# A change to a kernel

A Trainium2 kernel in raw Bass. Each change is traced through the code before it is run; then its result is given, and at the end why.

## The inputs

From the reference program:

~~~python
D_MODEL = 1024
BATCH = 1
SEQ = 512
DEPTH = 1
MEM_LEN = 256
ATTN_HEADS = 16
ATTN_KV_HEADS = 4
HEAD_DIM = 64
WINDOW = 128
BLOCK = 128
SSD_EXPAND = 2
D_INNER = SSD_EXPAND * D_MODEL
SSD_HEAD_DIM = 64
SSD_HEADS = D_INNER // SSD_HEAD_DIM
SSD_GROUPS = 8
D_STATE = 128
CONV_K = 5
CHUNK = 128
X_HEADS = 4
X_HEAD_DIM = 128
D_FF = 4 * D_MODEL
EPS = 1e-6
Q_W = ATTN_HEADS * HEAD_DIM
KV_W = ATTN_KV_HEADS * HEAD_DIM
BC_W = SSD_GROUPS * D_STATE
XBC_W = D_INNER + 2 * BC_W
DT_W = 2 * SSD_HEADS
GATE_W = 2 * D_MODEL
OFF_K = Q_W
OFF_V = OFF_K + KV_W
OFF_Z = OFF_V + KV_W
OFF_XBC = OFF_Z + D_INNER
OFF_DT = OFF_XBC + XBC_W
OFF_GATE = OFF_DT + DT_W
D_IN_PROJ = OFF_GATE + GATE_W
CHUNK_2 = 64
ROPE_THETA = 10000.0
A_HEADS = 8
A_DK = 64
A_DV = 64
CONV_K_2 = 4
B_HEADS = 8
B_KV_HEADS = 2
B_HD = 64
IDX_HEADS = 8
IDX_HD = 64
TOPK_MAX = 256
N_GROUPS = 4
EXPERTS_PER_GROUP = 4
N_EXPERTS = N_GROUPS * EXPERTS_PER_GROUP
TOPK_IN_GROUP = 2
D_EXPERT = 256
A_QK_W = A_HEADS * A_DK
def setup_inputs(seed=0):
    out = dict(first_inputs(seed))
    for name, value in second_inputs(seed + 1).items():
        if name != "x":
            out[name + "_2"] = value
    return out
def setup_inputs(seed=0):
    import zlib
    import numpy as np
    out = dict(_drawn_inputs(seed))
    spreads = {}
    factors = {'attn_sink': 7.432,
     'conv_b': 2.708,
     'd_skip': 3.666,
     'norm_cross': 5.583,
     'norm_mem': 5.48,
     'b_gate_2': 5.098,
     'a_norm_g_2': 3.445,
     'b_router_group_2': 27.217,
     'b_router_expert_2': 12.046,
     'final_norm_g_2': 8.0,
     'norm_ffn': 3.907,
     'norm2_g_2': 3.138}
    for name, (base, spread) in spreads.items():
        noise = np.random.default_rng([zlib.crc32(name.encode()), seed]).standard_normal(out[name].shape)
        drawn = base * np.exp(spread * noise) if base else spread * noise
        out[name] = jnp.asarray(drawn.astype(out[name].dtype))
    for name, factor in factors.items():
        out[name] = (out[name] * factor).astype(out[name].dtype)
    return out
~~~

## The kernel

This version passes the check below. Parts that the changes do not touch are left out, as marked.

~~~python
from contextlib import ExitStack
import numpy as np
import concourse.bass as bass
from concourse import mybir
ALU = mybir.AluOpType
ACT = mybir.ActivationFunctionType
F32 = mybir.dt.float32
I32 = mybir.dt.int32
F32R = mybir.dt.float32r
AX = mybir.AxisListType
P = 128
T = 512
NT = T // P
D = 1024
DC = D // P
# ... lines 16 to 22 left out
GH = SSD_HEADS // GROUPS
# ... lines 24 to 37 left out
EXPERTS, EG, DE = 16, 4, 256
# ... lines 39 to 46 left out
class Pair:
    def __init__(self, tensor):
        self.hi, self.lo = tensor[:, 0], tensor[:, 1]
    def shaped(self, chunks, n):
        part = Pair.__new__(Pair)
        part.hi, part.lo = (t.rearrange("p a b -> p (a b)")[:, 0:chunks * n].rearrange("p (a b) -> p a b", a=chunks)
                            for t in (self.hi, self.lo))
        return part
class Core:
    def __init__(self, nc, ctx):
        self.nc, self.ctx = nc, ctx
        self.ps = ctx.enter_context(nc.psum_tensor("ps", [P, 8, BANK], F32))
        self.ring = ctx.enter_context(nc.sbuf_tensor("ring", [P, 2, 4096], F32))
        self.ring_rounded = nc.alloc_sbuf_tensor_at("ring_rounded", [P, 2, 4096], F32R, offset=nc.sbuf_base - 4 * 8192)
        self.arena_size = 44800
        self.arena = ctx.enter_context(nc.sbuf_tensor("arena", [P, self.arena_size], F32))
# ... lines 63 to 99 left out
        for at in (hi_at, lo_at):
# ... lines 101 to 133 left out
    def __init__(self, kind, weights, act, kc, cols, slots, store, on="act", nt=T, needs=False, source=None,
                 follow=None, with_last=False, fresh=None, then=None, early=False):
        self.kind, self.weights, self.act, self.kc, self.cols = kind, weights, act, kc, cols
# ... lines 137 to 144 left out
        self.sem, self.base = sem, base
    def at(self, n):
        return self.sem, self.base + n
class Beside:
    def __init__(self, steps, costs=None, at=None, **engines):
        self.steps, self.engines, self.at = steps, engines, at
# ... lines 151 to 163 left out
class Project:
    SLOT = 2048
    RAW = 4
    def __init__(self, core, jobs, repeat=1, start=None, params=None, lead=None, beside=None, between_loads=None,
                 banks=4, rests="dve"):
        self.BANKS, self.rests = banks, rests
        self.core, self.repeat, self.pair, self.start = core, repeat, core.weights, start
# ... lines 171 to 176 left out
        chunks = follows = 0
# ... lines 178 to 197 left out
        self.count, self.chunks, self.follows = count, chunks, follows
# ... lines 199 to 223 left out
    def raw(self, k):
        par = k % self.RAW
        half = self.core.ring[:, par // 2, :]
        return half[:, (par % 2) * self.SLOT:(par % 2 + 1) * self.SLOT]
    def sync(self, sp):
        core = self.core
# ... lines 230 to 262 left out
        core, n = self.core, self.width(k)
# ... lines 264 to 266 left out
    def split_lo(self, eng, k, r):
        core, n = self.core, self.width(k)
        eng.wait_ge(core.hi_made, self.slot0 + k + 1 + r * self.n)
        eng.tensor_tensor(self.pair.lo[:, self.home(k), 0:n], self.raw(k)[:, 0:n],
                          self.pair.hi[:, self.home(k), 0:n].bitcast(F32), ALU.subtract).then_inc(core.split, 1)
# ... lines 272 to 278 left out
    def start_hi(self, act):
        if self.start:
            pair, source, kc, gain = self.start
            for c in range(kc):
                act.activation(pair.hi[:, c, :], source[:, c, :], ACT.Copy, scale=gain[:, c:c + 1]).then_inc(self.core.pair_hi, 1)
    def start_lo(self, dve):
        if self.start:
            pair, source, kc, gain = self.start
# ... lines 287 to 298 left out
    def source_lo(self, dve, k, r):
        if k < self.n and self.plan[k]["source"]:
            step = self.plan[k]
            j = step["j"]
            for c in range(j.kc):
                dve.wait_ge(self.core.pair_hi, self.chunk0 + step["chunks"] + c + 1 + r * self.chunks)
                dve.tensor_tensor(j.act.lo[:, c, 0:j.nt], j.source[:, c, 0:j.nt],
                                  j.act.hi[:, c, 0:j.nt].bitcast(F32), ALU.subtract).then_inc(self.core.pair_made, 1)
    def multiply(self, pe, k, r):
        core, nc = self.core, self.core.nc
# ... lines 309 to 315 left out
        for u in range(j.per_slot):
# ... lines 317 to 328 left out
            for c in range(j.kc):
                if step["source"] and u == 0:
                    pe.wait_ge(core.pair_made, self.chunk0 + step["chunks"] + c + 1 + r * self.chunks)
# ... lines 332 to 347 left out
        core, step = self.core, self.plan[k]
# ... lines 349 to 426 left out
class NormedPair:
    def __init__(self, core, src, gain, root, whole, pair, may_write):
        self.core, self.src, self.gain, self.root, self.whole, self.pair = core, src, gain, root, whole, pair
# ... lines 430 to 435 left out
    def scalar(self, act, c):
        if 0 <= c < DC:
            if c == 0:
                act.wait_ge(*self.may_write)
            act.wait_ge(self.core.scaled, self.scaled0 + c + 1)
            act.activation(self.pair.hi[:, c, :], self.whole[:, c, :], ACT.Copy).then_inc(self.core.pair_hi, 1)
    def vector(self, dve, c):
        if 0 <= c < DC:
            dve.scalar_tensor_tensor(out=self.whole[:, c, :], in0=self.src[:, c, :], scalar=self.gain[:, c:c + 1],
                                     in1=self.root.scale, op0=ALU.mult, op1=ALU.mult).then_inc(self.core.scaled, 1)
        if 1 <= c <= DC:
            dve.wait_ge(self.core.pair_hi, self.chunk0 + c)
            dve.tensor_tensor(self.pair.lo[:, c - 1, :], self.whole[:, c - 1, :], self.pair.hi[:, c - 1, :].bitcast(F32),
                              ALU.subtract).then_inc(self.core.pair_made, 1)
class TokenScale:
    def __init__(self, core, src, sq, scale, diag, small):
        self.core, self.src, self.sq, self.scale, self.diag, self.small = core, src, sq, scale, diag, small
# ... lines 453 to 461 left out
        core = self.core
# ... lines 463 to 475 left out
    def vector(self, dve):
        core = self.core
# ... lines 478 to 480 left out
        dve.tensor_scalar(v, core.ps[:, 4, 0:NT], 1.0 / D, EPS, ALU.mult, ALU.add).then_inc(var_ready, 1)
# ... lines 482 to 488 left out
class TokenScaleOfTwo:
    def __init__(self, core, src, sq, moving, scale, diag, one, both, small):
        self.core, self.src, self.sq, self.moving, self.scale, self.diag = core, src, sq, moving, scale, diag
        self.one, self.both, self.small = one, both, small
        self.n_squares, self.n_summed, self.n_var, self.n_root = core.norm_counts(DC, 2, 3, 2)
    def scalar(self, act):
# ... lines 495 to 498 left out
        for n, root in enumerate((self.one, r)):
            act.wait_ge(var_ready, self.n_var + n + 1)
            act.activation(root, v, ACT.Sqrt).then_inc(root_ready, 1)
    def tensor(self, pe, step):
        core = self.core
# ... lines 504 to 516 left out
    def vector(self, dve):
        core = self.core
# ... lines 519 to 522 left out
        dve.tensor_scalar(v, sums[:, :, 0], 1.0 / D, EPS, ALU.mult, ALU.add).then_inc(var_ready, 1)
# ... lines 524 to 527 left out
        dve.scalar_tensor_tensor(out=a, in0=sums[:, :, 1], scalar=1.0 / D, in1=a, op0=ALU.mult, op1=ALU.mult)
# ... lines 529 to 534 left out
        dve.tensor_tensor(self.diag, core.ident.unsqueeze(1).to_broadcast([P, NT, P]),
# ... lines 536 to 550 left out
def mixer_kernel(nc, IN, out, debug):
    with ExitStack() as ctx:
        core = Core(nc, ctx)
        ps = core.ps
        sem = core.semaphore
        core.norm_sems = [core.semaphore(n) for n in ("squares_ready", "squares_summed", "variance_ready", "root_ready")]
        core.scaled, core.scaled_count = core.semaphore("norm_scaled"), 0
        TILES = EXPERTS + 2 * T // P - 1
        normed_rows = nc.dram_tensor("normed_rows", (T, D), F32, kind="Internal").ap()
        expert_results = nc.dram_tensor("expert_results", (TILES * P, D), F32, kind="Internal").ap()
        core.ident = core.take(P)
        core.ones = core.take(P)
        LE, GT, LT, GE = (core.take(P) for _ in range(4))
        PROWS = 3
        rows = core.take(PROWS, P)
        cols = core.take(PROWS * P)
        col = {}
        pieces, at = [], 0
        for name, n in (("norm_mix", 8), ("norm_cross", 8), ("norm_mem", 8), ("norm_ffn", 8), ("norm_final", 8),
# ... lines 570 to 585 left out
        core.top = -(-core.top // 8) * 8
# ... lines 587 to 596 left out
        def stage_load():
            mark = core.top
            xt = core.take(NT, D)
# ... lines 600 to 643 left out
        def turn(src, dst, chunks, nt=T):
# ... lines 645 to 710 left out
        def stage_attention():
# ... lines 712 to 723 left out
            S, PR, PT = 6, 3, 3
# ... lines 725 to 732 left out
            def k_store(eng, i, u, acc, r):
                if u == 0:
                    eng.wait_ge(s_dist, 1)
                for half in range(2):
                    for copy in range(2):
                        ins = eng.tensor_tensor(keys[64 * copy:64 * copy + 64, 2 * u + half, copy, :],
# ... lines 739 to 944 left out
        def stages_ssd(attnT, gate_a):
# ... lines 946 to 979 left out
            def decay_vector(dve, step):
# ... lines 981 to 986 left out
                if step == 1:
# ... lines 988 to 991 left out
                    for d in range(2):
                        for c in range(NT):
                            ins = dve.scalar_tensor_tensor(out=a[:, d, c, :], in0=dt[:, d, c, :], scalar=-1.0,
                                                           in1=alog[:, d, :], op0=ALU.mult, op1=ALU.mult)
                    ins.then_inc(s_a_ready, 1)
# ... lines 997 to 1043 left out
            PAD = TAPS // 2
            up = core.take(4, T + 2 * PAD)
# ... lines 1046 to 1084 left out
            w_hi, w_split = (sem(f"ssd_{n}_then_expert_{later[n]}") for n in ("weights_hi_made", "weights_split"))
# ... lines 1086 to 1140 left out
            def ssd_tensor(pe):
                def features(g, n):
                    bank = BANKS_X[n]
                    pe.wait_ge(w_split, g * 5 + (n + 1))
# ... lines 1145 to 1179 left out
                def front(g, turn_last):
# ... lines 1181 to 1188 left out
                    pe.wait_ge(w_split, g * 5 + 5)
# ... lines 1190 to 1209 left out
                def back(g, between):
# ... lines 1211 to 1243 left out
            def ssd_scalar(act):
# ... lines 1245 to 1257 left out
                def copy_up(g, n):
                    act.wait_ge(u_ready, g * 4 + (n + 1))
                    after(act, conv_ready, g * 4)
                    act.activation(up[:, ORDER[n], PAD:PAD + T], ps[:, BANKS_X[n], :], ACT.Copy).then_inc(u_copied, 1)
# ... lines 1262 to 1277 left out
                def silu_z(g):
                    for t in range(NT):
                        act.wait_ge(z_ready, g * 4 + (t // 2 * 2 + 2))
                        act.activation(zt[:, t, :], ps[:, 4 + t // 2, t % 2 * GW:(t % 2 + 1) * GW],
                                       ACT.Silu).then_inc(z_stored, 1)
# ... lines 1283 to 1291 left out
                def back(g, between, early):
# ... lines 1293 to 1301 left out
                def root(g):
# ... lines 1303 to 1347 left out
            def ssd_vector(dve):
                def weights_lo(g, n):
                    src, hi, lo = weights_of(n)
                    dve.wait_ge(w_hi, g * 5 + (n + 1))
                    dve.tensor_tensor(lo, src, hi.bitcast(F32), ALU.subtract).then_inc(w_split, 1)
# ... lines 1353 to 1355 left out
                def conv(g, n):
# ... lines 1357 to 1360 left out
                    for k in range(1, TAPS):
                        dve.drain()
                        ins = dve.scalar_tensor_tensor(out=cv[:, j, :], in0=up[:, j, k:k + T],
# ... lines 1364 to 1366 left out
                def masks(g):
                    dve.wait_ge(cb_ready, g + 1)
                    for d, mask in enumerate((LE, GE)):
                        ins = dve.tensor_tensor(cb[:, d], ps[:, 3, :].rearrange("p (c n) -> p c n", c=NT),
# ... lines 1371 to 1398 left out
                def back(g, between):
# ... lines 1400 to 1426 left out
                def norm(g):
# ... lines 1428 to 1431 left out
                    for c in range(NT):
                        ins = dve.tensor_scalar(y[:, c, :], y[:, c, :], rr[:, c:c + 1], None, ALU.mult)
# ... lines 1434 to 1457 left out
            def ssd_pool(gp):
                def steps(g, n):
# ... lines 1460 to 1462 left out
                    for part, out in ((a_parts.lo, am[n % 2].lo), (a_parts.hi, am[n % 2].hi)):
                        table = part[:, 0, :].bitcast(F32).rearrange("p (d c h) -> p d c h", d=2, c=NT)
                        ins = gp.tensor_tensor(out.rearrange("p a (r l) -> p (a r) l", r=GH),
# ... lines 1466 to 1469 left out
                def weighted(g, n, t):
                    for c in range(NT):
                        ins = gp.tensor_tensor(heads(xw[:, n, c, :]), heads(xt[:, c, :]), per_head(t, g, n % 2, c), ALU.mult)
                    ins.then_inc(xw_ready, 1)
                def group(g):
# ... lines 1475 to 1484 left out
                    for c in range(NT):
                        ins = gp.tensor_tensor(heads(xd[:, c, :]), heads(xt[:, c, :]),
# ... lines 1487 to 1592 left out
        def stages_cross(memT):
# ... lines 1594 to 1603 left out
            normed = sem("cross_probs_normed")
# ... lines 1605 to 1610 left out
            root = TokenScale(core, xT, sq, *scale_buffers())
# ... lines 1612 to 1693 left out
        def stages_ffn():
            mark = core.top
            up = core.take(4, T)
            upT, hP = core.take_pair(DC, T), core.take_pair(DC, T)
            root = TokenScale(core, xT, hT, *scale_buffers())
# ... lines 1699 to 1728 left out
        def stages_second():
# ... lines 1730 to 1754 left out
            PAD = TAPS_2 - 1
            CV = 8
            up = core.take(12, T + PAD)
# ... lines 1758 to 1792 left out
            roots = TokenScaleOfTwo(core, xT, core.take(DC, T), one_and_gain, core.take(T), core.take(NT, P), final_root,
# ... lines 1794 to 1839 left out
            normed = NormedPair(core, xT, two_gains, roots, hT, hP, (s_x_parked, 32))
# ... lines 1841 to 1862 left out
            def conv_vector(dve, n):
# ... lines 1864 to 1871 left out
                if 2 <= n < 14:
                    c = n - 2
                    dve.wait_ge(s_tap, c + 1)
                    for k in range(1, TAPS_2):
                        ins = dve.scalar_tensor_tensor(out=cv[:, c % CV, :], in0=up[:, c, k:k + T],
# ... lines 1877 to 2023 left out
            LEVELS = 7
# ... lines 2025 to 2134 left out
            def probs_scalar(act, b):
                if b < NB:
# ... lines 2137 to 2141 left out
                    for i, h in enumerate(hs):
                        ins = act.activation(pr[:, b % 3, i * n:(i + 1) * n], s[:, b % 3, i * n:(i + 1) * n], ACT.Exp,
                                             bias=shift[:, t, h:h + 1], accum_out=total[:, t, h:h + 1])
                    ins.then_inc(probs_ready, 1)
# ... lines 2146 to 2153 left out
            def index_tensor(pe, step):
                kind, n, h = table[step] if step < len(table) else (None, 0, 0)
# ... lines 2156 to 2181 left out
            def index_scalar(act, step):
                kind, n, h = table[step] if step < len(table) else (None, 0, 0)
                if kind == "turn":
# ... lines 2185 to 2188 left out
                    if c in (4, 5, 10):
                        dst = ikF if c == 10 else kF[:, c - 4]
                        act.activation(dst[0:64, 0, :], src[0:64, :], ACT.Copy)
                        ins = act.activation(dst[64:128, 1, :], src[64:128, :], ACT.Copy)
                    else:
                        ins = act.activation(qF[:, c, :] if c < 4 else iqF[:, c - 6, :], src, ACT.Copy)
                    ins.then_inc(s_copied2, 1)
# ... lines 2196 to 2210 left out
            def index_vector(dve, step):
                kind, t, h = table[step - 1] if step else (None, 0, 0)
# ... lines 2213 to 2239 left out
                kind, n, h = table[step] if step < len(table) else (None, 0, 0)
# ... lines 2241 to 2372 left out
            S = core.take(4, P)
# ... lines 2374 to 2384 left out
            LAST = LEVELS - 1
# ... lines 2386 to 2395 left out
            def delta_pool(gp):
# ... lines 2397 to 2405 left out
                for c in range(NT):
                    if c + 1 < NT:
                        step_sizes(2 * c + 2)
                    for l in range(1, LEVELS):
                        for h in range(2):
# ... lines 2411 to 2414 left out
                            elif c:
                                gp.wait_ge(y_made, level_count(c - 1, LAST, h))
# ... lines 2417 to 2424 left out
            def delta_tensor(pe):
# ... lines 2426 to 2454 left out
                def level_y(c, l, h):
# ... lines 2456 to 2458 left out
                    else:
                        pe.wait_ge(x_start, 2 * c + h + 1)
                        if c:
                            pe.wait_ge(x_up, level_count(c - 1, LAST, h))
# ... lines 2463 to 2482 left out
                def uw(c):
                    pe.wait_ge(x_up, level_count(c, LAST, 1))
# ... lines 2485 to 2554 left out
            def delta_scalar(act):
# ... lines 2556 to 2562 left out
                def copy_turned(c):
                    for h in range(2):
                        act.wait_ge(n_turned, 2 * c + h + 1)
                        if c >= 2:
                            act.wait_ge(lmasked, level_count(c - 2, LAST, h))
# ... lines 2568 to 2573 left out
                for c in range(NT):
                    for l in range(1, LEVELS):
                        for h in range(2):
# ... lines 2577 to 2579 left out
                            elif c:
                                act.wait_ge(z_made, level_count(c - 1, LAST, h))
# ... lines 2582 to 2600 left out
            def delta_vector(dve):
# ... lines 2602 to 2617 left out
                def start_x(c):
                    dve.drain()
                    for h in range(2):
                        if c >= 2:
                            dve.wait_ge(y_made, level_count(c - 2, LAST, h))
# ... lines 2623 to 2626 left out
                def start_xt(c):
# ... lines 2628 to 2633 left out
                    for h in range(2):
                        dve.tensor_tensor(XT[c % 2][h], over(core.ident), XT[c % 2][h], ALU.subtract).then_inc(x_start, 1)
                def new_values(c):
                    dve.wait_ge(ws_ready, c + 1)
                    dve.tensor_tensor(V, U, scan_bank[0], ALU.subtract).then_inc(v_made, 1)
                def state(c):
# ... lines 2640 to 2647 left out
                    for q, n in of_head:
                        ins = dve.tensor_tensor(S[q, :, n], S[q, :, n], b4(scan_bank[0])[q, :, n], ALU.add)
                    ins.then_inc(state_up, 1)
# ... lines 2651 to 2690 left out
            gated, gate_b = core.take(DC, T), core.take(DC, T)
# ... lines 2692 to 2738 left out
            def back(sp):
# ... lines 2740 to 2800 left out
        def stages_moe():
            LG = EG + EXPERTS
            SPARE = TILES - EXPERTS
            x_tok = core.take(NT, D)
# ... lines 2805 to 2807 left out
            share = core.take(2, NT)
            var_in, root_in, newton_in = (core.take(NT) for _ in range(3))
            slot_i, expert_i = core.take(2, NT).bitcast(I32), core.take(8).bitcast(I32)
            rows_i = core.take(TILES + 1).bitcast(I32)
            mark = core.top
            wP = [core.take_pair(DC, 2 * DE) for _ in range(2)]
# ... lines 2814 to 2817 left out
            of_slot = core.take(2 * NT, P)
            over_edge = core.take(2 * NT, TILES + 1)
            in_tile, row_in_tile = core.take(2 * NT, TILES), core.take(2 * NT, TILES)
# ... lines 2821 to 2823 left out
            core.top = after - 2 * DC * 2 * DE
            gained_x = core.take(DC, T)
            logit = core.take(NT, LG)
            token, edge = core.take(2 * NT), core.take(TILES + 1)
# ... lines 2828 to 2836 left out
            spare_f, slot_f = core.take(SPARE), core.take(2, NT)
            assert core.top <= core.weights_at - 192
            core.top = mark + 2 * 8192
            h_tok = hT.rearrange("p c t -> p (c t)").rearrange("p (t d) -> p t d", t=NT)
            row_raw = [h_tok[:, i, :] for i in range(2)]
            small = xT.rearrange("p c t -> p (c t)")
            silu = [small[:, i * DE:(i + 1) * DE] for i in range(2)]
# ... lines 2844 to 2849 stand in the diff
            squares = core.take(NT, D)
            var, root, newton = (core.take(NT) for _ in range(3))
            core.top = mark
            (in_squares, in_var, in_root, in_scale, gained, gained_turned, weights_scaled, in_scaled) = router_signals
            s_up, s_down, s_router, s_h, s_y, s_back = (
# ... lines 2855 to 2858 left out
            (logits_made, turned, places_made, x_copied, consts, arg_ready, exps, sel_made, sums_made, slots_made, spares_made, w_hi, w_split, rows_turned, rows_hi, rows_split, up_made, silu_made, act_made, act_turned, act_copied, down_made, y_act, y_dve, joined, sq_made, var_made, root_made, normed) = expert_signals
# ... lines 2860 to 2868 left out
            def prefetch(sp):
# ... lines 2870 to 2872 left out
                sp.dma_start(wr[:, :, 0:EG], wg).then_inc(s_router[0], 16)
                sp.dma_start(wr[:, :, EG:LG], we).then_inc(s_router[0], 16)
                sp.dma_start(rb[:, 0:EG], broadcast(IN["b_router_group_2"], EG)).then_inc(s_router[0], 16)
                sp.dma_start(rb[:, EG:LG], broadcast(IN["b_router_expert_2"], EXPERTS)).then_inc(s_router[0], 16)
# ... lines 2877 to 2887 left out
            def sync(sp):
                for t in range(NT):
                    sp.wait_ge(*in_scaled.at(NT + t + 1))
                    sp.dma_start(normed_rows[t * P:(t + 1) * P, :], h_tok[:, t, :]).then_inc(rows_stored, 16)
                sp.wait_ge(*spares_made.at(1))
                spare = [sp.value_load(expert_i[0:1, k:k + 1], min_val=0, max_val=EXPERTS - 1) for k in range(SPARE)]
                which = list(range(EXPERTS)) + spare
                for t in range(-2, TILES + 1):
                    if t >= 1:
# ... lines 2897 to 2905 stand in the diff
                sp.wait_ge(*w_split.at(2 * TILES))
                sp.wait_ge(*up_made.at(TILES))
                sp.dma_start(gain, broadcast(IN["final_norm_g_2"], D)).then_inc(s_router[0], 16)
                for t in range(NT):
                    sp.wait_ge(*normed.at(t + 1))
                    sp.dma_start(out[0, t * P:(t + 1) * P, :], x_tok[:, t, :]).then_inc(s_out, 16)
                sp.wait_ge(s_out, 16 * NT)
            def tensor(pe):
                for n in range(2 * NT):
                    t, half = n // 2, n % 2
                    if n >= 6:
                        pe.wait_ge(*x_copied.at(n - 5))
                    for c in range(4):
                        mm = nc.tensor.transpose(ps[:, 2 + n % 6, c * P:(c + 1) * P],
                                                 xT[:, 4 * half + c, t * P:(t + 1) * P], core.ident)
# ... lines 2921 to 2927 left out
                for n in range(2 * NT):
                    half, t = n // NT, n % NT
                    if t == 0:
                        pe.wait_ge(*gained.at(4 * (half + 1)))
# ... lines 2932 to 2935 left out
                    for c in range(4):
                        mm = nc.tensor.transpose(ps[:, 2 + n % 6, c * P:(c + 1) * P],
                                                 gained_x[:, 4 * half + c, t * P:(t + 1) * P], core.ident)
# ... lines 2939 to 2942 left out
                nc.tensor.matmul(ps[:, 0, 64:128], core.ones, flat, start=True, stop=True).then_inc(sums_made.sem, 1)
                pe.wait_ge(*places_made.at(1))
                for n in range(2 * NT):
                    mm = nc.tensor.matmul(ps[:, 1, 0:TILES], of_slot[:, n, :], row_in_tile[:, n, :], start=n == 0,
                                          stop=n == 2 * NT - 1)
                mm.then_inc(rows_listed, 1)
                def turn_rows(i):
                    pe.wait_ge(s_h[i % 2], 16 * (i // 2 + 1))
                    if i:
                        pe.wait_ge(*rows_split.at(2 * i))
                    else:
                        pe.wait_ge(*slots_made.at(1))
                    for k in range(DC):
                        mm = nc.tensor.transpose(ps[:, k // 4, k % 4 * P:(k % 4 + 1) * P],
# ... lines 2957 to 2972 stand in the diff
                        pe.wait_ge(*act_copied.at(i))
                    for k in range(2):
                        mm = nc.tensor.transpose(ps[:, 4, k * P:(k + 1) * P],
                                                 act[i % 2].rearrange("p (m k) -> p k m", k=2)[:, k, :], core.ident)
                    mm.then_inc(act_turned.sem, 1)
                def down(i):
                    pe.wait_ge(*act_copied.at(i + 1))
                    pe.wait_ge(s_down[i % 2], 16 * (i // 2 + 1))
                    if i:
                        pe.wait_ge(*y_act.at(i))
                        pe.wait_ge(*y_dve.at(i))
                    w = down_raw[i % 2].rearrange("p (k n) -> p k n", k=2)
                    for half in range(2):
                        for k in range(2):
# ... lines 2987 to 3002 stand in the diff
                        a.wait_ge(*up_made.at(i - 1))
                    if i == 1:
                        a.wait_ge(*slots_made.at(1))
                    for j in range(2):
                        n = 2 * (i % 3) + j
                        a.wait_ge(s_up[n], 16 * (i // 3 + 1))
                        a.activation(wP[i % 2].hi[:, :, j * DE:(j + 1) * DE],
                                     up_raw[n].rearrange("p (k n) -> p k n", k=DC), ACT.Copy).then_inc(w_hi.sem, 1)
                def rows_hi_(i):
                    for half in range(2):
                        a.wait_ge(*rows_turned.at(2 * i + half + 1))
                        if i >= 2:
                            a.wait_ge(*up_made.at(i - 1))
                        a.activation(rowsP[i % 2].hi[:, 4 * half:4 * half + 4, :],
                                     ps[:, half, :].rearrange("p (k n) -> p k n", k=4), ACT.Copy).then_inc(rows_hi.sem, 1)
                for n in range(2 * NT):
                    a.wait_ge(*x_copied.at(n + 1))
                    a.activation(squares_in[:, n, :], x_tok[:, n // 2, n % 2 * 512:(n % 2 + 1) * 512], ACT.Square,
# ... lines 3021 to 3028 left out
                a.activation(e4, e4, ACT.Exp)
                a.drain().then_inc(exps.sem, 1)
                a.wait_ge(*in_scale.at(1))
                for n in range(2 * NT):
                    half, t = n // NT, n % NT
# ... lines 3034 to 3039 stand in the diff
                for t in range(TILES + 1):
                    if t:
# ... lines 3042 to 3057 stand in the diff
                    a.wait_ge(*joined.at(t + 1))
                    a.activation(squares[:, t, :], x_tok[:, t, :], ACT.Square, accum_out=var[:, t:t + 1])\
                        .then_inc(sq_made.sem, 1)
                    if t % 2:
                        a.wait_ge(*var_made.at(t // 2 + 1))
                        a.activation(root[:, t - 1:t + 1], var[:, t - 1:t + 1], ACT.Sqrt).then_inc(root_made.sem, 1)
# ... lines 3064 to 3077 left out
            def in_norm(dve):
                dve.wait_ge(s_router[0], 64)
                dve.tensor_tensor(wr, wr, col["norm2_g_2"].unsqueeze(2).to_broadcast([P, DC, LG]), ALU.mult)\
                    .then_inc(weights_scaled.sem, 1)
                for n in range(2 * NT):
                    dve.wait_ge(*turned.at(n + 1))
                    dve.tensor_copy(x_tok[:, n // 2, n % 2 * 512:(n % 2 + 1) * 512], ps[:, 2 + n % 6, :])\
# ... lines 3085 to 3088 left out
                dve.tensor_scalar(var_in, var_in, 1.0 / D, EPS, ALU.mult, ALU.add).then_inc(in_var.sem, 1)
# ... lines 3090 to 3092 left out
            def router(dve):
                dve.wait_ge(*consts.at(1))
# ... lines 3095 to 3114 left out
                dve.wait_ge(*exps.at(1))
# ... lines 3116 to 3148 left out
            def places(dve):
                dve.wait_ge(*sums_made.at(1))
# ... lines 3151 to 3173 left out
                dve.tensor_tensor(b, a, extra, ALU.subtract)
# ... lines 3175 to 3179 left out
                dve.tensor_tensor(slots16, b, base16, ALU.subtract)
# ... lines 3181 to 3193 left out
                for n, chosen in enumerate((first16, second16)):
                    dve.tensor_reduce(slot_f[:, n, :], chosen, AX.X, ALU.add)
                dve.drain()
                slots = slot_f.rearrange("p n t -> p (n t)")
                dve.tensor_tensor(over_edge, slots.unsqueeze(2).to_broadcast([P, 2 * NT, TILES + 1]),
                                  edge.unsqueeze(1).to_broadcast([P, 2 * NT, TILES + 1]), ALU.is_ge)
                dve.drain()
                dve.tensor_reduce(tile_of, over_edge, AX.X, ALU.add)
                dve.tensor_tensor(in_tile, over_edge[:, :, 0:TILES], over_edge[:, :, 1:TILES + 1], ALU.subtract)
                dve.drain()
                dve.scalar_tensor_tensor(out=place_in, in0=tile_of, scalar=-float(P), in1=slots, op0=ALU.mult, op1=ALU.add)
                dve.tensor_tensor(row_in_tile, in_tile, token.unsqueeze(2).to_broadcast([P, 2 * NT, TILES]), ALU.mult)
                dve.drain()
# ... lines 3207 to 3212 stand in the diff
                dve.drain().then_inc(slots_made.sem, 1)
            def vector(dve):
                def weights_lo(i):
                    for j in range(2):
                        n = 2 * (i % 3) + j
                        dve.wait_ge(*w_hi.at(2 * i + j + 1))
                        dve.tensor_tensor(wP[i % 2].lo[:, :, j * DE:(j + 1) * DE],
                                          up_raw[n].rearrange("p (k n) -> p k n", k=DC),
                                          wP[i % 2].hi[:, :, j * DE:(j + 1) * DE].bitcast(F32), ALU.subtract)\
                            .then_inc(w_split.sem, 1)
                def rows_lo(i):
                    for half in range(2):
                        dve.wait_ge(*rows_hi.at(2 * i + half + 1))
                        dve.tensor_tensor(rowsP[i % 2].lo[:, 4 * half:4 * half + 4, :],
                                          ps[:, half, :].rearrange("p (k n) -> p k n", k=4),
                                          rowsP[i % 2].hi[:, 4 * half:4 * half + 4, :].bitcast(F32), ALU.subtract)\
                            .then_inc(rows_split.sem, 1)
                in_norm(dve)
                router(dve)
                places(dve)
# ... lines 3233 to 3279 stand in the diff
                        allow_small_or_imprecise_dtypes=True)
                for j in range(EG):
                    gp.memset(rank[:, j:j + 1], float(EG - j))
                gp.iota(edge, pattern=[[P, TILES + 1]], base=0, channel_multiplier=0, allow_small_or_imprecise_dtypes=True)
# ... lines 3284 to 3289 stand in the diff
                    if i >= 2:
                        gp.wait_ge(*rows_turned.at(2 * (i - 1)))
# ... lines 3292 to 3299 stand in the diff
                                              in_offset=bass.IndirectOffsetOnAxis(ap=slot_i[:, n, t:t + 1], axis=0))\
                            .then_inc(s_back[t], 16)
            def all_loads(sp):
                prefetch(sp)
                sync(sp)
# ... lines 3305 to 3315 left out
        core.top = mark2
# ... lines 3317 to 3319 left out
        core.top = mark2 = core.top - DC * T
# ... lines 3321 to 3326 left out
        core.top = mark2
# ... lines 3328 to 3386 left out
~~~

## The check

Each version is built for the chip and then run in the instruction-level simulator with its race detector on. The run must end, and the outputs must be finite and agree with the reference within bounds. A version can fail by a data race, a semaphore race, a deadlock, NaN or inf, wrong values, a read of memory that it has not written, or a refusal by the build. The simulator fills memory that was never written with NaN and refuses most reads of bytes that still belong to an earlier tile.

## Change 1, to the kernel above

~~~diff
--- before.py
+++ after.py
@@ -2844,6 +2844,11 @@
             act = [small[:, (2 + i) * DE:(3 + i) * DE] for i in range(2)]
             actT = [small[:, (4 + i) * DE:(5 + i) * DE].rearrange("p (k n) -> p k n", k=2) for i in range(2)]
             y = [small[:, (6 + 4 * i) * DE:(10 + 4 * i) * DE] for i in range(2)]
+            last_parts, last_turned, second_diag = (h_tok[:, 2 + i // 2, i % 2 * 512:(i % 2 + 1) * 512]
+                                                    .rearrange("p (t n) -> p t n", t=NT) for i in range(3))
+            last_share = h_tok[:, 3, 512:512 + 2 * NT]
+            LAST = TILES - 1
+            JOIN_BANKS = ((0, 1), (2, 3), (5, 6), (4, 7))
             core.top = mark
             gain = core.take(D)
             back = core.take(2, NT, D)
@@ -2897,9 +2902,11 @@
                         if t + 1 < TILES:
                             sp.wait_ge(*down_made.at(t))
                             load_down(sp, t + 1, which[t + 1])
-                        sp.wait_ge(*y_act.at(t))
-                        sp.wait_ge(*y_dve.at(t))
-                        sp.dma_start(expert_results[(t - 1) * P:t * P, :], y[(t - 1) % 2]).then_inc(s_y[(t - 1) % 2], 16)
+                        if t - 1 < LAST:
+                            sp.wait_ge(*y_act.at(t))
+                            sp.wait_ge(*y_dve.at(t))
+                            sp.dma_start(expert_results[(t - 1) * P:t * P, :], y[(t - 1) % 2])\
+                                .then_inc(s_y[(t - 1) % 2], 16)
                     if 3 <= t + 5 < TILES:
                         sp.wait_ge(*w_split.at(2 * (t + 3)))
                         load_up(sp, t + 5, which[t + 5])
@@ -2957,16 +2964,18 @@
                                                  row_raw[i % 2].rearrange("p (m k) -> p k m", k=DC)[:, k, :], core.ident)
                         if k % 4 == 3:
                             mm.then_inc(rows_turned.sem, 1)
-                def up(i):
-                    pe.wait_ge(*rows_split.at(2 * (i + 1)))
-                    pe.wait_ge(*w_split.at(2 * (i + 1)))
-                    if i >= 2:
-                        pe.wait_ge(*act_made.at(i - 1))
+                def up(i, chunks=range(DC)):
+                    if 0 in chunks:
+                        pe.wait_ge(*rows_split.at(2 * (i + 1)))
+                        pe.wait_ge(*w_split.at(2 * (i + 1)))
+                        if i >= 2:
+                            pe.wait_ge(*act_made.at(i - 1))
                     rows_i, w_i = rowsP[i % 2], wP[i % 2]
-                    for k in range(DC):
+                    for k in chunks:
                         mm = product(nc, ps[:, 2 + i % 2, :], (rows_i.hi[:, k, :], rows_i.lo[:, k, :]),
                                      (w_i.hi[:, k, :], w_i.lo[:, k, :]), start=k == 0, stop=k == DC - 1)
-                    mm.then_inc(up_made.sem, 1)
+                    if DC - 1 in chunks:
+                        mm.then_inc(up_made.sem, 1)
                 def turn_act(i):
                     pe.wait_ge(*act_made.at(i + 1))
                     if i:
@@ -2987,16 +2996,42 @@
                             mm = nc.tensor.matmul(ps[:, 5 + half, :], actT[i % 2][:, k, :],
                                                   w[:, k, half * 512:(half + 1) * 512], start=k == 0, stop=k == 1)
                     mm.then_inc(down_made.sem, 1)
+                def turn_last_parts():
+                    pe.wait_ge(*consts.at(2))
+                    for t in range(NT):
+                        mm = nc.tensor.transpose(ps[:, 7, t * P:(t + 1) * P], last_parts[:, t, :], core.ident)
+                    mm.then_inc(sums_made.sem, 1)
+                def join_rows():
+                    pe.wait_ge(*exps.at(2))
+                    pe.wait_ge(*y_act.at(TILES))
+                    pe.wait_ge(*y_dve.at(TILES))
+                    for t in range(NT):
+                        for half in range(2):
+                            nc.tensor.matmul(ps[:, JOIN_BANKS[t][half], :], last_turned[:, t, :],
+                                             y[LAST % 2][:, half * 512:(half + 1) * 512], start=True, stop=False)
+                        pe.wait_ge(s_back[t], 32)
+                        for half in range(2):
+                            mm = nc.tensor.matmul(ps[:, JOIN_BANKS[t][half], :], second_diag[:, t, :],
+                                                  back[:, 1, t, half * 512:(half + 1) * 512], start=False, stop=True)
+                        mm.then_inc(down_made.sem, 1)
                 turn_rows(0)
-                for t in range(TILES + 1):
-                    if t < TILES:
-                        up(t)
+                for t in range(LAST):
+                    up(t)
                     if t:
                         turn_act(t - 1)
-                    if t + 1 < TILES:
-                        turn_rows(t + 1)
+                    turn_rows(t + 1)
                     if t:
                         down(t - 1)
+                    if t == LAST - 8:
+                        turn_last_parts()
+                up(LAST, range(0, 4))
+                turn_act(LAST - 1)
+                up(LAST, range(4, 6))
+                down(LAST - 1)
+                up(LAST, range(6, DC))
+                turn_act(LAST)
+                down(LAST)
+                join_rows()
             def scalar(a):
                 def weights_hi(i):
                     if i >= 2:
@@ -3034,6 +3069,9 @@
                     a.wait_ge(*gained_turned.at(n + 1))
                     a.activation(h_tok[:, t, half * 512:(half + 1) * 512], ps[:, 2 + n % 6, :], ACT.Copy,
                                  scale=root_in[:, t:t + 1]).then_inc(in_scaled.sem, 1)
+                def gate_hidden(t):
+                    a.wait_ge(*up_made.at(t + 1))
+                    a.activation(silu[t % 2], ps[:, 2 + t % 2, 0:DE], ACT.Silu).then_inc(silu_made.sem, 1)
                 weights_hi(0)
                 rows_hi_(0)
                 weights_hi(1)
@@ -3042,16 +3080,19 @@
                         a.wait_ge(*act_turned.at(t))
                         a.activation(actT[(t - 1) % 2], ps[:, 4, 0:DE].rearrange("p (k n) -> p k n", k=2), ACT.Copy)\
                             .then_inc(act_copied.sem, 1)
-                    if t < TILES:
-                        a.wait_ge(*up_made.at(t + 1))
-                        a.activation(silu[t % 2], ps[:, 2 + t % 2, 0:DE], ACT.Silu).then_inc(silu_made.sem, 1)
-                    if t + 1 < TILES:
+                    if t < LAST:
+                        gate_hidden(t)
                         rows_hi_(t + 1)
                     if t:
                         a.wait_ge(*down_made.at(t))
                         if t >= 3:
                             a.wait_ge(s_y[(t - 1) % 2], 16 * ((t - 1) // 2))
                         a.activation(y[(t - 1) % 2][:, 0:512], ps[:, 5, :], ACT.Copy).then_inc(y_act.sem, 1)
+                    if t == LAST:
+                        gate_hidden(t)
+                    if t == LAST - 7:
+                        a.wait_ge(*sums_made.at(2))
+                        a.activation(last_turned.rearrange("p t n -> p (t n)"), ps[:, 7, :], ACT.Copy).then_inc(exps.sem, 1)
                     if t + 2 < TILES:
                         weights_hi(t + 2)
                 for t in range(NT):
@@ -3207,6 +3248,8 @@
                 dve.tensor_tensor(of_slot, place_in.unsqueeze(2).to_broadcast([P, 2 * NT, P]),
                                   lane.unsqueeze(1).to_broadcast([P, 2 * NT, P]), ALU.is_equal)
                 dve.drain().then_inc(places_made.sem, 1)
+                dve.tensor_scalar(slot_f, slot_f, LAST * P - 1.0, None, ALU.min)
+                dve.drain()
                 dve.tensor_copy(slot_i, slot_f)
                 dve.wait_ge(rows_listed, 1)
                 dve.tensor_copy(rows_i[:, 0:TILES], ps[:, 1, 0:TILES])
@@ -3233,47 +3276,57 @@
                 weights_lo(0)
                 rows_lo(0)
                 weights_lo(1)
+                def gated(t):
+                    dve.wait_ge(*silu_made.at(t + 1))
+                    dve.tensor_tensor(act[t % 2], silu[t % 2], ps[:, 2 + t % 2, DE:2 * DE], ALU.mult)\
+                        .then_inc(act_made.sem, 1)
                 for t in range(TILES + 1):
-                    if t < TILES:
-                        dve.wait_ge(*silu_made.at(t + 1))
-                        dve.tensor_tensor(act[t % 2], silu[t % 2], ps[:, 2 + t % 2, DE:2 * DE], ALU.mult)\
-                            .then_inc(act_made.sem, 1)
-                    if t + 1 < TILES:
+                    if t < LAST:
+                        gated(t)
                         rows_lo(t + 1)
                     if t:
                         dve.wait_ge(*down_made.at(t))
                         if t >= 3:
                             dve.wait_ge(s_y[(t - 1) % 2], 16 * ((t - 1) // 2))
                         dve.tensor_copy(y[(t - 1) % 2][:, 512:1024], ps[:, 6, :]).then_inc(y_dve.sem, 1)
+                    if t == LAST:
+                        gated(t)
                     if t + 2 < TILES:
                         weights_lo(t + 2)
                 def join(t):
                     dve.wait_ge(s_back[t], 32)
-                    for n in range(2):
-                        dve.drain()
-                        ins = dve.scalar_tensor_tensor(out=x_tok[:, t, :], in0=back[:, n, t, :], scalar=share[:, n, t:t + 1],
-                                                       in1=x_tok[:, t, :], op0=ALU.mult, op1=ALU.add)
+                    dve.scalar_tensor_tensor(out=x_tok[:, t, :], in0=back[:, 0, t, :], scalar=share[:, 0, t:t + 1],
+                                             in1=x_tok[:, t, :], op0=ALU.mult, op1=ALU.add)
+                    dve.drain()
+                    dve.wait_ge(*down_made.at(TILES + t + 1))
+                    for half in range(2):
+                        part = x_tok[:, t, half * 512:(half + 1) * 512]
+                        ins = dve.tensor_tensor(part, ps[:, JOIN_BANKS[t][half], :], part, ALU.add)
                     ins.then_inc(joined.sem, 1)
                 def variance(t):
                     dve.wait_ge(*sq_made.at(t + 2))
                     dve.tensor_scalar(var[:, t:t + 2], var[:, t:t + 2], 1.0 / D, EPS, ALU.mult, ALU.add)\
                         .then_inc(var_made.sem, 1)
-                def last_norm(t):
+                def roots(t):
                     dve.wait_ge(*root_made.at(t // 2 + 1))
                     newton_rsqrt(core, dve, *(z[:, t:t + 2] for z in (var, root, newton)))
-                    if t == 0:
-                        dve.wait_ge(s_router[0], 64 + 16)
-                    for n in (t, t + 1):
-                        dve.scalar_tensor_tensor(out=x_tok[:, n, :], in0=x_tok[:, n, :], scalar=root[:, n:n + 1], in1=gain,
-                                                 op0=ALU.mult, op1=ALU.mult).then_inc(normed.sem, 1)
+                def scaled(t):
+                    dve.scalar_tensor_tensor(out=x_tok[:, t, :], in0=x_tok[:, t, :], scalar=root[:, t:t + 1], in1=gain,
+                                             op0=ALU.mult, op1=ALU.mult).then_inc(normed.sem, 1)
+                dve.wait_ge(*consts.at(2))
                 join(0)
                 join(1)
                 join(2)
                 variance(0)
-                last_norm(0)
+                roots(0)
+                dve.wait_ge(s_router[0], 64 + 16)
+                scaled(0)
                 join(3)
+                scaled(1)
                 variance(2)
-                last_norm(2)
+                roots(2)
+                scaled(2)
+                scaled(3)
             def pool(gp):
                 gp.iota(base16, pattern=[[P, EXPERTS]], base=0, channel_multiplier=0, allow_small_or_imprecise_dtypes=True)
                 gp.iota(order, pattern=[[1, SPARE], [0, EXPERTS]], base=0, channel_multiplier=0,
@@ -3284,6 +3337,20 @@
                 gp.iota(lane, pattern=[[1, P]], base=-P, channel_multiplier=0, allow_small_or_imprecise_dtypes=True)
                 gp.iota(token, pattern=[[0, 2], [P, NT]], base=0, channel_multiplier=1, allow_small_or_imprecise_dtypes=True)
                 gp.drain().then_inc(consts.sem, 1)
+                flat_share = share.rearrange("p n t -> p (n t)")
+                def last_tile(i):
+                    if i == 4:
+                        gp.tensor_tensor(last_share, in_tile[:, :, LAST], flat_share, ALU.mult)
+                        gp.drain()
+                        gp.tensor_tensor(of_slot, of_slot, last_share.unsqueeze(2).to_broadcast([P, 2 * NT, P]), ALU.mult)
+                    if i == 6:
+                        gp.tensor_tensor(flat_share, flat_share, last_share, ALU.subtract)
+                        gp.tensor_tensor(last_parts, of_slot[:, 0:NT, :], of_slot[:, NT:2 * NT, :], ALU.add)
+                    if i == 8:
+                        gp.drain()
+                        gp.tensor_tensor(second_diag, core.ident.unsqueeze(1).to_broadcast([P, NT, P]),
+                                         share[:, 1, :].unsqueeze(2).to_broadcast([P, NT, P]), ALU.mult)
+                        gp.drain().then_inc(consts.sem, 1)
                 gp.wait_ge(rows_stored, 16 * NT)
                 gp.wait_ge(*slots_made.at(1))
                 for i in range(TILES):
@@ -3292,8 +3359,10 @@
                     gp.indirect_dma_start(out=row_raw[i % 2], out_offset=None, in_=normed_rows,
                                           in_offset=bass.IndirectOffsetOnAxis(ap=rows_i[:, i:i + 1], axis=0))\
                         .then_inc(s_h[i % 2], 16)
-                gp.wait_ge(s_y[0], 16 * (TILES - TILES // 2))
-                gp.wait_ge(s_y[1], 16 * (TILES // 2))
+                    last_tile(i)
+                gp.wait_ge(*up_made.at(TILES))
+                gp.wait_ge(s_y[0], 16 * (LAST - LAST // 2))
+                gp.wait_ge(s_y[1], 16 * (LAST // 2))
                 for t in range(NT):
                     for n in range(2):
                         gp.indirect_dma_start(out=back[:, n, t, :], out_offset=None, in_=expert_results,
~~~

### Trace

1. Hunks in order.
- Buffers: `last_parts`, `last_turned` and `second_diag` are views of `h_tok` rows 2 and 3, with `last_share` at row 3, 512:520. `LAST` = 22 and `JOIN_BANKS` are new.
- Sync: no store of tile 22.
- Tensor: `up` takes chunks. `turn_last_parts` (bank 7, `sums_made` 2) and `join_rows` (all eight banks, `down_made` 24 to 27) are new, and the tail is reordered.
- Scalar: `gate_hidden` moves at t=22. Bank 7 is copied to `last_turned` (`exps` 2).
- Vector, places: `slot_f` is clamped.
- Vector, loop: `gated` moves at t=22. `join` reads PSUM, and `last_norm` is split.
- Pool: `last_tile` at i=4, 6, 8 (`consts` 2), a wait on `up_made`, and a smaller `s_y[0]` count.

2. Constants: TILES = 16+8-1 = 23, so `LAST*P - 1.0` = 2815. Stored tiles 0..21 fill rows 0..2815 of `expert_results`. Does the clamp let a gather touch an unwritten row? Row 2815 belongs to tile 21, which is stored. Slots of 2816 and above read it and must have zero weight. `in_tile[:, :, 22]` is 1 exactly for 2816 <= slot < 2944, and `flat_share - last_share` zeroes those. The clamp is preceded by the drain after `of_slot` and followed by its own drain before `tensor_copy(slot_i, slot_f)`. `place_in` was computed from the unclamped slots.

3. The algebra. `last_parts[token, t, j]` is the sum over both choices of share × one-hot. The transpose gives [j, token], and used as lhsT against `y[0]` (22 % 2 = 0) it yields token rows. `second_diag` adds share[1] × `back[:, 1]`, and Vector adds share[0] × `back[:, 0]`. The index order is (n t) in `flat_share`, in `slots` and in `of_slot`. This is the intended sum.

4. Does `h_tok` rows 2..3 have a remaining reader? `row_raw` uses rows 0 and 1. The stores to `normed_rows` finish before `gp.wait_ge(rows_stored, 16 * NT)` passes, ahead of every `last_tile`. `y[1]` ends at 14·256 = 3584 of `xT`, a different buffer. The exact place of `of_slot` and `in_tile` depends on omitted lines (2814 to 2817), so whether the tile loop overwrites them cannot be told.

5. Semaphores `s_y`: stores of even tiles 0..20 number 11, odd tiles 1..21 number 11. Pool waits 16·(22-11) = 176 and 16·11 = 176. Scalar and Vector at t=23 wait `s_y[0]` >= 176, met by tiles 0..20. At t=22 they wait `s_y[1]` >= 160, tiles 1..19. All are reachable.

6. Tail for a cycle.
- PE runs up(22, 0..3), then turn_act(21), which needs `act_made` 22 from `gated(21)` at Vector t=21.
- It then runs chunks 4..5, then down(21), which needs `act_copied` 22. Scalar does that first at t=22.
- Chunks 6..7 raise `up_made` 23. Scalar has by then passed `down_made` 22 and runs `gate_hidden(22)`. Vector runs its copy and `gated(22)`, giving `act_made` 23.
- turn_act(22) and down(22) follow, with `act_copied` 23 at Scalar t=23. No cycle.
- The open accumulation in bank 2 is untouched by banks 4, 5 and 6. The Trainium skill's PSUM page says a first matmul clears bits only in its own bank.

7. Middle trip. PE at the end of t=14 runs `turn_last_parts` with `consts.at(2)`. Pool gives that after gather 8, which waits only `rows_turned` 14. Scalar at t=15 waits `sums_made.at(2)` after `down_made` 15, and PE has already issued the transposes. Bank 7's earlier reader, the scaled copy into `h_tok`, is ordered through `rows_stored` and `s_h`.

8. `join_rows` banks. Banks 0 and 1 were last read by the row splits, waited on by up(22). Bank 2 is closed by `act_made` 23, bank 3 by `act_made` 22, bank 4 by `act_copied` 23, banks 5 and 6 by `y_act`/`y_dve` 23, bank 7 by `exps` 2. No bank is reused inside. Vector reads after `down_made` 24+t, attached to that t's last matmul.

9. `back` lies at mark+1024..9216, over `wP[0]` and the start of `wP[1]`. Tile 22 is no longer stored, so the old `s_y` wait no longer proves that PE is through. The new `gp.wait_ge(*up_made.at(TILES))` supplies this. Splits are covered since up(22) waits `w_split` 46.

10. Vector norm: join(t) drains between its write of `x_tok` and the PSUM add. Each add has one PSUM input. `scaled(0)` follows `sq_made` 2, and `scaled(2)` follows `sq_made` 4, so Scalar's reads are over. `s_router[0]` is still waited before `gain` is used. Join reads of `share` come after `consts.at(2)`.

11. Pool, by trips.
- i=4: `last_share` is written, then `gp.drain()`, then `of_slot` is multiplied in place with no drain and no increment.
- i=5: wait `rows_turned` 8, gather 5.
- i=6: wait `rows_turned` 10, gather 6, then `flat_share` is written and `last_parts` is formed from `of_slot[:, 0:NT, :]` and `of_slot[:, NT:2 * NT, :]`.
- i=8: `gp.drain()`, then `second_diag`.
What orders the i=4 write of `of_slot` before the i=6 read?

12. `rows_turned` 10 means tiles 0..4 are turned, which needs gather 4. Gather 4 was issued before `last_tile(4)`. Gather 5 follows the multiply, but its turning (12) is first waited at i=7. So no semaphore on this path carries the multiply's completion. The gathers do not read `of_slot`. The Trainium skill's GPSIMD page says completion gates only whoever waits on the semaphore and does not hold back the next Pool instruction. Here each core reads its own partitions, which softens the hazard on silicon but is no recorded order.

13. Compare i=8: `share` written at i=6 is also separated by two gathers, and there a drain stands first. At i=4 a drain stands between `last_share` and its reader. The `of_slot` pair alone has neither. Other in-place products (`join`, `conv`, `places`) carry drains as well. `last_share` at i=6 is covered by the i=4 drain, so only `of_slot` remains.

14. Weighing. Counts, banks, tail order and algebra close. The single access left open is Pool's read of `of_slot` at i=6 after its undrained write at i=4. A race detector that asks for a drain or wait between dependent instructions on one engine would report it, before any output is compared. If gathers on Pool count as ordering, the version should pass. The forecast is a data race, with passing as the real alternative.

Verdict before the run: it fails with a data race (chance of passing: 42 in 100).

### Result

The version failed with a data race.

~~~text
RaceCondition: Single-core race (core 0)
READ(arena) without proper synchronization with prior op WRITE(arena) which is Pool instruction #590, but this READ is only synchronized with Pool instructions through #589.
Prior Instruction I-19688 :  PL TensorTensor out=[dt.float32@arena_set+42848:[[44800, 128], [1, 1024]]] in=[dt.float32@arena_set+42848:[[44800, 128], [1, 1024]], dt.float32@arena_set+9248:[[44800, 128], [1, 8], [0, 128]]] op=AluOpType.mult 
Current Instruction I-19698 :  PL TensorTensor out=[dt.float32@arena_set+7712:[[44800, 128], [1, 512]]] in=[dt.float32@arena_set+42848:[[44800, 128], [1, 512]], dt.float32@arena_set+43360:[[44800, 128], [1, 512]]] op=AluOpType.add 
~~~

## Trying a fix

Steps 12 and 13 found it. Pool instruction #590, I-19688, is the in-place `ALU.mult` on `of_slot` at arena offset 42848; I-19698 is the `last_parts` add reading 42848 and 43360, synchronized only through #589. A drain must stand between them.

~~~diff
--- before.py
+++ after.py
@@ -3345,4 +3345,5 @@
                         gp.tensor_tensor(of_slot, of_slot, last_share.unsqueeze(2).to_broadcast([P, 2 * NT, P]), ALU.mult)
                     if i == 6:
+                        gp.drain()
                         gp.tensor_tensor(flat_share, flat_share, last_share, ALU.subtract)
                         gp.tensor_tensor(last_parts, of_slot[:, 0:NT, :], of_slot[:, NT:2 * NT, :], ALU.add)
~~~

The drain at `i == 6` completes the `of_slot` product before `last_parts` reads it, and the existing drain at `i == 8` covers `flat_share` and `last_parts`. It changes no semaphore count, takes no space and adds no wait on another engine, so no cycle arises. The remaining risk is a fault that the race hid: an overlap with buffers on left-out lines, or the new tail and `join_rows`, which the run had likely not reached. Counts and bank orders there close in the trace, so passing is likelier. Chance of passing: 80 in 100.

The patched version passed the check.

The run confirms that a drain before the `last_parts` add orders it after the `of_slot` product, and that no second fault shows in the check; the patched version was not run on a chip. The patch cures the fault for the check with a real order. It gives up the freedom of the `i == 6` steps to start before Pool's earlier work is complete. A drain directly after the multiply at `i == 4` would be another place.

## Why change 1 failed

The deciding rule comes from the message: for the checker, a Pool read of an earlier Pool write needs a drain or wait that covers the write, and program order is not enough. Before the change the printed Pool code neither wrote nor read `of_slot`: Vector built it, and its drain raised `places_made` before PE read it.

Both Pool instructions span the same partitions, so each Q7 core reads what it wrote itself. The Trainium skill's GPSIMD page names stale reads for partitions that a different core wrote.

On a chip. Only the checker objects to this; by the code and the pages no harm to the result on a chip follows (not run).

The trace in hindsight. The forecast was right, and by the real cause; steps 11 to 13 decided it. The recounts hold: 2815, 176 and 160 for `s_y`, `rows_turned` 14 at gather 8, and `back` ending at mark+9216. Step 4 left the place of `of_slot` and `in_tile` open because of omitted lines; the message places `of_slot` and `last_share` in the arena, and the patched version met no objection to any of these buffers. The doubt in step 14, whether gathers on Pool count as ordering, is settled for the checker: two stood between and did not. The trace named no second fault, and none showed.

To carry over. When compute steps are spread between gathers on the Pool queue, check for each read of an earlier Pool result that a drain, or a wait which truly follows from that write, stands between the write and the read; intervening gathers and waits on older work do not count for the checker.
